# A change to a kernel

A Trainium2 kernel in raw Bass. Each change is traced through the code before it is run; then its result is given, and at the end why.

## The inputs

From the reference program:

~~~python
D_MODEL = 1024
BATCH = 1
SEQ = 512
DEPTH = 2
DEC_BATCH = 8
DEC_SEQ = 8
PAST_LEN = 4096
PAGE_SIZE = 128
POOL_WINDOWS = (2, 4, 8, 16)
POOL_GROUPS = 4
POOL_GW = D_MODEL // 16
POOL_W = POOL_GROUPS * POOL_GW
POOL_KEEP = max(POOL_WINDOWS) - 1
MLA_HEADS = 8
QK_NOPE = D_MODEL // 16
QK_ROPE = D_MODEL // 32
V_HEAD = D_MODEL // 16
Q_LORA = 3 * D_MODEL // 8
KV_LORA = D_MODEL // 4
ROPE_THETA = 10000.0
MLA_SCALE = (QK_NOPE + QK_ROPE) ** -0.5
Q_BLOCK = 128
GM_CHUNK = 128
GM_GROUPS = 4
GM_GC = D_MODEL // 16
GM_W = GM_GROUPS * GM_GC
D_FF = ((8 * D_MODEL // 3 + 255) // 256) * 256
CONV_W = 3
N_GATES = 3
IN_SIZES = (POOL_W, Q_LORA, KV_LORA, QK_ROPE, GM_W, GM_W, N_GATES * D_MODEL)
IN_COLS = sum(IN_SIZES)
IN_SPLITS = tuple(int(v) for v in np.cumsum(IN_SIZES)[:-1])
ALPHA = (2.0 * DEPTH) ** 0.25
BETA = (8.0 * DEPTH) ** -0.25
RMS_EPS = 1e-6
LN_EPS = 1e-5
kernel_name = "hybrid_pool_mla_gmlp_deepnorm_step"
~~~

The reference program's inputs, by name, type and shape:

~~~text
x_prompt: float32 [1, 512, 1024]
x_sample: float32 [8, 8, 1024]
cache_ckv: float32 [2, 320, 128, 256]
cache_kpe: float32 [2, 320, 128, 32]
state_pool: float32 [2, 8, 15, 256]
state_ffn: float32 [2, 8, 2, 5632]
page_table: int32 [8, 32]
w_in: float32 [2, 1024, 4512]
pool_w: float32 [2, 4, 64, 64]
pool_scale: float32 [2, 256]
w_pool_out: float32 [2, 256, 1024]
q_norm_g: float32 [2, 384]
w_uq: float32 [2, 384, 768]
kv_norm_g: float32 [2, 256]
w_uk: float32 [2, 256, 8, 64]
w_uv: float32 [2, 256, 8, 64]
w_mla_out: float32 [2, 512, 1024]
v_norm_g: float32 [2, 256]
v_norm_b: float32 [2, 256]
w_spatial: float32 [2, 4, 128, 128]
b_spatial: float32 [2, 4, 128]
w_gmlp_out: float32 [2, 256, 1024]
w_out: float32 [2, 1024, 1024]
ln1_g: float32 [2, 1024]
ln1_b: float32 [2, 1024]
w_up: float32 [2, 1024, 5632]
conv_w: float32 [2, 3, 5632]
conv_b: float32 [2, 5632]
w_down: float32 [2, 2816, 1024]
ln2_g: float32 [2, 1024]
ln2_b: float32 [2, 1024]
~~~

## The kernel

This version passes the check below. Parts that the changes do not touch are left out, as marked.

~~~python
from contextlib import ExitStack
import concourse.bass as bass
from concourse import mybir
F32 = mybir.dt.float32
F32R = mybir.dt.float32r
I32 = mybir.dt.int32
ALU = mybir.AluOpType
ACT = mybir.ActivationFunctionType
AX = mybir.AxisListType
P = 128
D = 1024
DT = D // P
SEQ = 512
DB, DS = 8, 8
NS = DB * DS
T = SEQ + NS
HT = T // 2
DEPTH = 2
PAGES = 32
WINDOWS = (2, 4, 8, 16)
KEEP = max(WINDOWS) - 1
HEADS, NOPE, ROPE, VH = 8, 64, 32, 64
QL, KL = 384, 256
QT, KT = QL // P, KL // P
FF = 2816
FT = FF // P
FH = FT // 2
SCALE = float((NOPE + ROPE) ** -0.5)
ALPHA = float((2.0 * DEPTH) ** 0.25)
RMS_EPS, LN_EPS = 1e-6, 1e-5
NEG = -1.0e30
KR0 = 256 + QL + KL
UV0 = KR0 + ROPE
GATE0 = UV0 + 512
EXTP = KEEP + SEQ
EXTS = KEEP + DS
EXT = EXTP + DB * EXTS
CVP, CVS = 2 + SEQ, 2 + DS
CV = CVP + DB * CVS
# ... lines 40 to 46 stand in the diff
UW = FH * P
WSTEP = 128
M_IN, M_UQ, M_MIX, M_OUT, M_FFN = 0, 6, 10, 34, 38
M_HALF = FH + DT // 2
NM = M_FFN + 2 * M_HALF
C_PS, C_QG, C_KG, C_VG, C_VB, C_1G, C_1B, C_2G, C_2B = 0, 2, 5, 7, 9, 11, 19, 27, 35
C_CW, C_CB = 43, 43 + 3 * 2 * FT
NPAR = C_CB + 2 * FT
N_STORES = 15
N_MEET = 6
CONST_COLS = [("ident", 128), ("rot", 128), ("cos", T), ("sin", T), ("triu", 128), ("cmask", 128),
# ... lines 58 to 69 stand in the diff
        top = [0]
        def region(nbytes):
            base = top[0]
            top[0] += (nbytes + 31) // 32 * 32
            return base
        r_x = region(DT * TB)
        r_xs = region(2 * DT * TB)
        r_m = region(2 * FH * TB)
        r_y = region(4 * TB)
        r_z = region(11 * TB)
        r_q = region(18432)
# ... lines 81 to 87 stand in the diff
            return nc.alloc_sbuf_tensor_at("m_" + name, shape, dt, offset=base + offset, align_bytes=4)
        X = at("X", [P, DT, T], F32, r_x)
        XH = at("XH", [P, DT, T], F32R, r_xs)
        XL = at("XL", [P, DT, T], F32R, r_xs + DT * TB)
        LSQ = at("LSQ", [P, DT, T], F32, r_xs + DT * TB)
        Z = at("Z", [P, 10, T], F32, r_z)
        XIO = at("XIO", [P, 5, D], F32, r_z)
        SQ = at("SQ", [P, 7, T], F32, r_xs)
        T1 = at("T1", [P, 2, EXT], F32, r_xs + 7 * TB)
        T2 = at("T2", [P, 2, EXT], F32, r_xs + 7 * TB + 2 * EXT * 4)
        DD = at("DD", [P, 2, T], F32, r_xs + 7 * TB + 4 * EXT * 4)
        PTO = at("PTO", [P, 2, 256], F32, r_xs + 9 * TB + 4 * EXT * 4)
        CQH = at("CQH", [P, QT, T], F32R, r_xs)
        CQL = at("CQL", [P, QT, T], F32R, r_xs + 3 * TB)
        QR = at("QR", [64, 4, T], F32, r_xs + 6 * TB)
        ROT = at("ROT", [P, T], F32, r_xs + 10 * TB)
        WUKN = at("WUKN", [P, KT, 512], F32, r_xs + 11 * TB)
        WKZH = at("WKZH", [P, 2, KL], F32R, r_xs + 30784)
        WKZL = at("WKZL", [P, 2, KL], F32R, r_xs + 32832)
# ... lines 107 to 109 left out
        CKH = at("CKH", [P, KT, T], F32R, r_m + 12 * TB)
        CKL = at("CKL", [P, KT, T], F32R, r_m + 14 * TB)
        KPF = at("KPF", [64, T], F32, r_m + 16 * TB)
        OAC = at("OAC", [P, DB, KL], F32, r_m + 17 * TB)
        CKS = at("CKS", [P, KT, NS], F32, r_m + 17 * TB + 8192)
        VN = at("VN", [NS, KL], F32, r_m + 17 * TB + 8704)
        o = r_m
        EX = at("EX", [P, 2, EXT], F32, o); o += 2 * EXT * 4
        RS = at("RS", [P, 3, T], F32, o); o += 3 * TB
# ... lines 119 to 123 left out
        STN = at("STN", [DB * KEEP, 256], F32, o); o += 1024
        BSP = at("BSP", [P, 2, P], F32, o); o += 1024
        PWB = at("PWB", [P, 2, P], F32, o); o += 1024
        assert o <= r_m + 12 * TB
# ... lines 128 to 144 stand in the diff
        NMX = at("NMX", [P, DB, 5], F32, o); o += DB * 5 * 4
        SU = at("SU", [P, DB, 4], F32, o); o += DB * 16
        AL = at("AL", [P, DB, 4], F32, o); o += DB * 16
        LR = at("LR", [P, DB], F32, o); o += DB * 4
# ... lines 149 to 154 left out
        o = r_xs
# ... lines 156 to 158 left out
        WUKH = at("WUKH", [P, KT, 512], F32R, o); o += 4096
        WUKL = at("WUKL", [P, KT, 512], F32R, o); o += 4096
        assert o <= r_xs + 2 * DT * TB
        KNH = at("KNH", [P, 4, SEQ], F32R, r_z)
# ... lines 163 to 167 left out
        MAX = at("MAX", [P, 2, 16, 2], F32, r_t + 4096)
        SUM = at("SUM", [P, 2, 16, 2], F32, r_t + 4096 + 256)
# ... lines 170 to 178 left out
        RN = at("RN", [P, T], F32, r_q + TB)
        FTS = at("FTS", [18, 2 * FH, P], F32, r_q + 2 * TB)
        SF = at("SF", [16, 2 * FF], F32, r_z)
        SFT = at("SFT", [P, 2 * FT, 16], F32, r_z + 22528)
        o = r_z
# ... lines 184 to 187 left out
        HX = at("HX", [P, T], F32, o); o += TB
        assert o <= r_z + 22528
        HH = at("HH", [P, FH, T], F32R, r_m)
        HL = at("HL", [P, FH, T], F32R, r_m + FH * TB)
        WS = at("WS", [P, 2, UW], F32, r_w)
        WH = at("WH", [P, 2, UW], F32R, r_w + 2 * UW * 4)
        WL = at("WL", [P, 2, UW], F32R, r_w + 4 * UW * 4)
        CST = at("CST", [P, CONST_W], F32, r_c)
# ... lines 196 to 205 stand in the diff
            col += n
        IDR = at("IDR", [P, P], F32R, r_q + 16384)
        CM3 = at("CM3", [P, 384], F32R, r_q + 16896)
        PS = ctx.enter_context(nc.psum_tensor("PS", [P, 8, 512], F32))
        CREDIT = {
            "w_lo": 2, "mm_done0": 1, "mm_done1": 1, "mm_free0": 1, "mm_free1": 1,
            "n_lo": DT, "pv_mm": RAWS, "o_acc": 1,
# ... lines 213 to 216 left out
        S = {}
        for names in (
                "w_landed0 w_landed1 w_hi w_lo",
                "mm_done0 mm_done1 mm_free0 mm_free1",
                "met_pe met_act met_dve past",
                "consts params par_mm table idx_ready x_in x_mm x_ready x_hi x_lo y_mm y_tok y_stored "
                "stored",
                "n_xs n_sum n_xc n_sq n_ss n_var n_std n_xn n_x n_hi n_lo",
                "pw_zero br_in qkv_sq v_sum v_centred v_sq ss br_var br_std v_scaled v_norm v_turned vt",
                "st_mm st_ev ws_mm wx8 bd_mm bdw dd ya_mm ya tl pool_tail pto sp_mm",
# ... lines 227 to 233 stand in the diff
                "a_s_mm a_max a_exp a_turned a_pt0 a_pt1 a_pv a_yb yt_mm yb_hi yb_lo",
                "xr_hi xr_lo y_hi y_lo m_sum m_hi m_lo",
                "sf_in sf_turned sft e_prefix0 e_prefix1 e_free0 e_free1 c_ready silu h_ready h_hi h_lo "
                "ft_mm ft_ev",
        ):
# ... lines 239 to 242 left out
        def landings(l, slot, u):
            return l * len(range(slot, NU2, RAWS)) + len(range(slot, u, RAWS))
        def meet(e, mine, l, k):
            e.drain().then_inc(S[mine], 1)
            for other in ("met_pe", "met_act", "met_dve"):
                e.wait_ge(S[other], l * N_MEET + k + 1)
# ... lines 249 to 253 left out
        def pair(par, rows=slice(0, P)):
            return PS[rows, 2 * par:2 * par + 2, 0:HT]
        def packed(par):
# ... lines 257 to 263 left out
        def _(sp):
# ... lines 265 to 272 left out
            sp.dma_start(CST[:, :], consts).then_inc(S["consts"], 16)
            sp.dma_start(XIO[:, 0:4, :], x_prompt.rearrange("o (k p) d -> p (o k) d", p=P))\
                .then_inc(S["x_in"], 16)
            sp.dma_start(XIO[0:NS, 4, :], x_sample.rearrange("b t d -> (b t) d"))\
                .then_inc(S["x_in"], 16)
            for l in range(DEPTH):
# ... lines 279 to 289 left out
            sp.wait_ge(S["y_stored"], 32)
        @block.gpsimd
        def _(pool):
            for name, n in CREDIT.items():
# ... lines 294 to 321 stand in the diff
        @block.scalar
        def _(act):
            def copy(out, in_):
# ... lines 325 to 329 left out
            act.dma_start(PTB[:, :], page_table.rearrange("b n -> (b n)").partition_broadcast(P))\
                .then_inc(S["table"], 16)
            for ll in range(DEPTH):
                row = 0
                for w in (pool_scale, q_norm_g, kv_norm_g, v_norm_g, v_norm_b, ln1_g, ln1_b, ln2_g, ln2_b):
                    n = w.shape[1] // P
                    act.dma_start(NPT[row:row + n, ll, 0, :], w[ll].rearrange("(n p) -> n p", p=P))\
                        .then_inc(S["params"], 16)
                    row += n
                taps = conv_w[ll].rearrange("k (n p) -> (k n) p", p=P)
                act.dma_start(NPT[:, ll, 1, :], taps[0:P]).then_inc(S["params"], 16)
                act.dma_start(NPT[0:4, ll, 2, :], taps[P:P + 4]).then_inc(S["params"], 16)
# ... lines 342 to 349 left out
            def norm(n, g0, b0):
# ... lines 351 to 355 left out
                for k in range(DT):
                    act.wait_ge(S["n_xn"], n * DT + k + 1)
                    nc.scalar.activation(X[:, k, :], X[:, k, :], ACT.Identity, bias=PAR[:, b0 + k:b0 + k + 1],
                                         scale=PAR[:, g0 + k:g0 + k + 1]).then_inc(S["n_x"], 1)
                    act.wait_ge(S["n_x"], n * DT + k + 1)
                    copy(XH[:, k, :], X[:, k, :]).then_inc(S["n_hi"], 1)
            for l in range(DEPTH):
# ... lines 363 to 386 left out
                for i in range(2):
                    ins = nc.scalar.activation(Z[:, 8 + i, :], Z[:, 8 + i, :], ACT.Identity,
                                               bias=PAR[:, C_VB + i:C_VB + i + 1],
                                               scale=PAR[:, C_VG + i:C_VG + i + 1])
                ins.then_inc(S["v_norm"], 1)
# ... lines 392 to 399 left out
                for i in range(2):
                    ins = nc.scalar.activation(h2(YA[:, i, :]), pair(i), ACT.Copy,
                                               scale=PAR[:, C_PS + i:C_PS + i + 1])
                ins.then_inc(S["ya"], 1)
# ... lines 404 to 418 left out
                act.wait_ge(S["kpe"], l + 1)
# ... lines 420 to 428 left out
                for h in range(2):
                    ins = copy(WUKT[:, 2 * h:2 * h + 2, :], PS[:, h, :].rearrange("p (n c) -> p n c", n=2))
                ins.then_inc(S["wukt"], 1)
# ... lines 432 to 436 left out
                copy(KTO[0:NS, 4, :], PS[0:NS, 7, 4 * ROPE:5 * ROPE]).then_inc(S["cto"], 1)
# ... lines 438 to 441 left out
                for dst, src in ((o_ckv_s, CTO), (o_kpe_s, KTO)):
                    act.dma_start(dst[bass.ds(l, 1)].rearrange("o b t c -> (o b t) c"), src[0:NS, 4, :])\
                        .then_inc(S["stored"], 16)
                copy(VN[:, :], CTO[0:NS, 4, :])
                act.wait_ge(S["wukt"], l + 1)
                act.wait_ge(S["wk_zero"], l + 1)
                with act.Fori(0, 4) as i:
                    act.wait_ge(S["qs_mm"], CREDIT["qs_mm"] + l * 4 + i)
                    for e in range(2):
                        half = slice(64 * e, 64 * e + 64)
                        ins = copy(WKZH[half, e, :],
                                   WUKT[half, bass.ds(i, 1), :].rearrange("p o c -> p (o c)"))
                    ins.then_inc(S["ws_hi"], 1)
                act.wait_ge(S["stored"], (l * N_STORES + 7) * 16)
                past(act)
                meet(act, "met_act", l, 2)
                act.dma_start(WUK2[:, :, :], w_uk[bass.ds(l, 1)].rearrange("o (k p) h n -> p (o k) (h n)", p=P))\
# ... lines 459 to 465 stand in the diff
                copy(PT[0:NS, :, :], PS[0:NS, 6, :].rearrange("p (t q) -> p t q", t=4)).then_inc(S["in_pt"], 1)
                def keys(u):
                    for half in range(2):
                        act.wait_ge(S["kt_mm"], (l * NU2 + u) * 4 + 2 * half + 1)
                        copy(KT2[:, half, 0, :], PS[:, 2 + 2 * half, :]).then_inc(S["kt_act"], 1)
                def probs(u):
                    act.wait_ge(S["p_turned"], l * NU2 + u + 1)
                    act.wait_ge(S["pv_mm"], CREDIT["pv_mm"] + l * NU2 + u)
                    if u == 0:
                        act.wait_ge(S["in_pv"], l + 1)
                    copy(PT[:, :, :], PS[:, 6, :].rearrange("p (j q) -> p j q", j=4)).then_inc(S["pt_ev"], 1)
# ... lines 477 to 484 stand in the diff
                    keys(u)
                    if u >= 1:
                        probs(u - 1)
                    exponentials(u)
                probs(NU2 - 1)
                act.wait_ge(S["cdf"], l + 1)
                nc.scalar.activation(CEX[:, :, :], CDF[:, :, :], ACT.Exp).then_inc(S["cex"], 1)
# ... lines 492 to 494 left out
                meet(act, "met_act", l, 3)
# ... lines 496 to 499 left out
                copy(IDR[:, :], C["ident"])
                for z in (0, 2):
                    nc.scalar.activation(CM3[:, z * P:(z + 1) * P], C["ident"], ACT.Copy, scale=0.0)
                copy(CM3[:, P:2 * P], C["cmask"]).then_inc(S["pre_hi"], 1)
# ... lines 504 to 511 left out
                def exponentials(u):
                    n = (u % 4 + 1) * P
                    act.wait_ge(S["a_max"], l * 16 + u + 1)
                    for e in range(2):
                        slot = 2 * (u % 2) + e
                        act.wait_ge(S["a_turned"], CREDIT["a_turned"] + l * 32 + 2 * u + e - 3)
                        nc.scalar.activation(PP[:, slot, 0:n], PS[:, slot, 0:n], ACT.Exp,
                                             bias=MAX[:, 1, u, e:e + 1], scale=SCALE,
                                             accum_out=SUM[:, 0, u, e:e + 1]).then_inc(S["a_exp"], 1)
# ... lines 521 to 579 left out
                for hf in range(2):
# ... lines 581 to 583 left out
                    for q, (t0, t1) in enumerate(((0, 8), (8, 16), (16, 22))):
                        act.wait_ge(S["ft_mm"], CREDIT["ft_mm"] + (l * 2 + hf) * 3 + q + 1)
                        bank = 4 + 2 * (q % 2)
                        for h in range(2):
                            a, z = t0 + 4 * h, min(t0 + 4 * h + 4, t1)
                            ins = copy(FTS[:, a:z, :], PS[0:18, bank + h, 0:(z - a) * P]
                                       .rearrange("p (n c) -> p n c", n=z - a))
                        ins.then_inc(S["ft_ev"], 1)
                    act.wait_ge(S["ft_ev"], CREDIT["ft_ev"] + (l * 2 + hf) * 3 + 3)
                    for par in range(2):
                        src = FTS[:, par * FH:(par + 1) * FH, :].rearrange("p n c -> p (n c)")
                        for dst, rows in ((o_ffn_p, slice(0, 2)), (o_ffn_s, slice(2, 18))):
                            act.dma_start(
                                dst[bass.ds(l, 1), :, :, bass.ds(hf * (FH * P) + par * FF, FH * P)]
                                .rearrange("o b k c -> (o b k) c"), src[rows]).then_inc(S["stored"], 16)
# ... lines 599 to 611 left out
        def _(pe):
# ... lines 613 to 630 left out
            def tile_of(l, u, wpar, m, par, kts, xh, xl, w=None, rows=P, parts=None, before=0, at0=0):
# ... lines 632 to 634 left out
                project(par, kts, w, xh, xl, rows, parts, before, at0).then_inc(S[f"mm_done{par}"], 1)
# ... lines 636 to 650 left out
            ident = C["ident"]
            pe.wait_ge(S["consts"], 16)
# ... lines 653 to 667 left out
            for l in range(DEPTH):
# ... lines 669 to 730 left out
                for u in range(2):
# ... lines 732 to 734 left out
                    for j in range(2):
                        tile_of(l, U_UQ + u, u, M_UQ + 2 * u + 1, j, QT, of(CQH), of(CQL),
                                w=lambda part, k: part[:, u, k * 384 + 256 + j * 64:k * 384 + 256 + (j + 1) * 64],
                                rows=64)
# ... lines 739 to 754 left out
                pe.wait_ge(S["kpe"], l + 1)
                for tt in range(5):
                    n = P if tt < 4 else NS
                    bank = 2 + tt // 2 if tt < 4 else 6
                    for ct in range(KT):
                        at0 = (tt % 2) * 256 + ct * P if tt < 4 else ct * P
                        pe.transpose(PS[0:n, bank, at0:at0 + P], Z[:, 3 + ct, tt * P:tt * P + n], ident)
                    mm = pe.transpose(PS[0:n, 7, tt * ROPE:(tt + 1) * ROPE], Z[0:ROPE, 5, tt * P:tt * P + n],
                                      ident[0:ROPE, 0:ROPE])
# ... lines 764 to 766 left out
                with pe.Fori(0, 4) as i:
# ... lines 768 to 770 left out
                    for e in range(2):
                        pe.matmul(PS[:, 5, e * NS:(e + 1) * NS], C["sel"][0:64, e * P:(e + 1) * P],
                                  tile(QPE, i)[:, SEQ:T], start=True, stop=True)
                        for ct in range(KT):
                            c = slice(ct * P, (ct + 1) * P)
                            mm = three(PS[:, 4, (2 * e + ct) * NS:(2 * e + ct + 1) * NS],
                                       WKZH[:, e, c], WKZL[:, e, c], qh, ql, True, True)
# ... lines 778 to 784 stand in the diff
                mm.then_inc(S["in_mm"], 1)
                def turn_keys(u):
                    pe.wait_ge(S[f"g_landed{u % RAWS}"], 32 * landings(l, u % RAWS, u + 1))
                    for half in range(2):
                        for ct in range(KT):
                            for j in range(4):
                                c = j * KL + ct * P
# ... lines 792 to 820 stand in the diff
                    for j in range(4):
                        for half in range(2):
                            mm = pe.matmul(PS[64 * half:64 * half + 64, 7, 0:KL], PT[:, j, 64 * half:64 * half + 64],
# ... lines 824 to 843 stand in the diff
                values(NU2 - 1)
                pe.wait_ge(S["cmb"], l + 1)
                pe.matmul(PS[:, 0, 0:2 * DB], C["swap"], CMB[:, :, :].rearrange("p a b -> p (a b)"), start=True, stop=True)\
                    .then_inc(S["sw_mm"], 1)
                pe.wait_ge(S["dg"], l + 1)
                for ct in range(KT):
                    for b in range(DB):
                        mm = pe.matmul(PS[:, 4 + ct, b * NS:(b + 1) * NS], OAC[:, b, ct * P:(ct + 1) * P], DG[:, b, :],
                                       start=True, stop=True)
                    mm.then_inc(S["ol_mm"], 1)
                meet(pe, "met_pe", l, 3)
                pe.wait_ge(S["pre_lo"], 2 * l + 1)
                for i in range(4):
                    for ct in range(KT):
                        c = slice(i * P, (i + 1) * P)
                        mm = three(PS[:, i, :], WUKH[:, ct, c], WUKL[:, ct, c],
                                   CKH[:, ct, 0:SEQ], CKL[:, ct, 0:SEQ], ct == 0, ct == KT - 1)
# ... lines 861 to 978 left out
            pe.wait_ge(S["n_lo"], CREDIT["n_lo"] + 2 * DEPTH * DT)
# ... lines 980 to 988 left out
        def _(dve):
# ... lines 990 to 994 left out
            def norm(n):
# ... lines 996 to 999 left out
                for k in range(DT):
                    dve.scalar_tensor_tensor(out=h2(X[:, k, :]), in0=pair(2), scalar=-1.0 / D,
                                             in1=h2(X[:, k, :]), op0=ALU.mult, op1=ALU.add)\
                        .then_inc(S["n_xc"], 1)
                dve.wait_ge(S["n_ss"], n + 1)
                dve.tensor_scalar(h2(RN[:, :]), pair(3), 1.0 / D, LN_EPS, ALU.mult, ALU.add)\
# ... lines 1006 to 1009 left out
                for k in range(DT):
                    dve.tensor_tensor(X[:, k, :], X[:, k, :], RN[:, :], ALU.mult).then_inc(S["n_xn"], 1)
                    if k >= 2:
                        split(k - 2)
                split(DT - 2)
                split(DT - 1)
            dve.wait_ge(S["table"], 16)
# ... lines 1017 to 1033 stand in the diff
                dve.tensor_copy(PARS[:, ll, C_CW:C_CW + P], PS[:, 4 + ll, P:2 * P])
                ins = dve.tensor_copy(PARS[:, ll, C_CW + P:NPAR], PS[:, 4 + ll, 2 * P:2 * P + 48])
            ins.then_inc(S["idx_ready"], 1)
            for k in range(DT):
# ... lines 1038 to 1045 left out
            for l in range(DEPTH):
                dve.tensor_copy(PAR[:, :], PARS[:, bass.ds(l, 1), :].rearrange("p o n -> p (o n)"))
# ... lines 1048 to 1063 left out
                for i in range(2):
                    ins = dve.scalar_tensor_tensor(out=h2(Z[:, 8 + i, :]), in0=pair(2), scalar=-1.0 / 256,
                                                   in1=h2(Z[:, 8 + i, :]), op0=ALU.mult, op1=ALU.add)
                ins.then_inc(S["v_centred"], 1)
                dve.wait_ge(S["ss"], l + 1)
                for k, (bank, n, eps) in enumerate(((0, QL, RMS_EPS), (1, KL, RMS_EPS), (3, 256, LN_EPS))):
                    ins = dve.tensor_scalar(h2(RS[:, k, :]), pair(bank), 1.0 / n, eps, ALU.mult, ALU.add)
                ins.then_inc(S["br_var"], 1)
                dve.wait_ge(S["st_mm"], l + 1)
                for i in range(2):
                    ins = dve.tensor_copy(seqs(EX[:, i, EXTP:EXT], EXTS)[:, :, 0:KEEP],
                                          PS[:, 4, i * P:i * P + 120].rearrange("p (b k) -> p b k", b=DB))
                ins.then_inc(S["st_ev"], 1)
# ... lines 1077 to 1086 left out
                for i in range(2):
                    ins = dve.tensor_tensor(Z[:, 8 + i, :], Z[:, 8 + i, :], RS[:, 2, :], ALU.mult)
                ins.then_inc(S["v_scaled"], 1)
                dve.wait_ge(S["bd_mm"], l + 1)
                dve.tensor_tensor(BDW[:, :, :], PS[0:NS, 4, 0:256].rearrange("p (g c) -> p g c", g=4),
                                  C["bmask"][0:NS, :].rearrange("p (o c) -> p o c", o=1).to_broadcast([NS, 4, NS]),
                                  ALU.mult).then_inc(S["bdw"], 1)
# ... lines 1094 to 1107 left out
                for i in range(2):
                    for e, src in ((0, T1), (1, T2)):
# ... lines 1110 to 1113 left out
                        ins = dve.scalar_tensor_tensor(
# ... lines 1115 to 1118 left out
                ins.then_inc(S["dd"], 1)
                dve.drain()
                for i in range(2):
                    ins = dve.tensor_copy(T1[:, i, 0:DB * KEEP].rearrange("p (b k) -> p b k", b=DB),
                                          seqs(EX[:, i, EXTP:EXT], EXTS)[:, :, DS:EXTS])
                ins.then_inc(S["tl"], 1)
# ... lines 1125 to 1129 left out
                for i in range(2):
                    for e in range(2):
                        half = slice(64 * e, 64 * e + 64)
                        g = 2 * i + e
                        bias = BSP[half, i, :].rearrange("p (o t) -> p o t", o=1)
# ... lines 1135 to 1151 left out
                dve.tensor_tensor(Z[:, 5, :], Z[:, 5, :], ROT[:, :], ALU.add).then_inc(S["kpe"], 1)
# ... lines 1153 to 1174 left out
                with dve.Fori(0, 4) as i:
                    dve.wait_ge(S["ws_hi"], l * 4 + i + 1)
                    for e in range(2):
                        half = slice(64 * e, 64 * e + 64)
                        ins = lo(WKZL[half, e, :], WUKT[half, bass.ds(i, 1), :].rearrange("p o c -> p (o c)"),
                                 WKZH[half, e, :])
                    ins.then_inc(S["ws_lo"], 1)
                    dve.wait_ge(S["qs_mm"], CREDIT["qs_mm"] + l * 4 + i + 1)
                    for e in range(2):
                        for ct in range(KT):
                            dst = QSF[:, ct, :].rearrange("p (b h t) -> p b h t", b=DB, h=HEADS)
                            dst = dst[:, :, bass.ds(2 * i + e, 1), :].rearrange("p b o t -> p b (o t)")
                            c = (2 * e + ct) * NS
                            dve.tensor_copy(dst, PS[:, 4, c:c + NS].rearrange("p (b t) -> p b t", b=DB))
                        dst = QSP[:, :].rearrange("p (b h t) -> p b h t", b=DB, h=HEADS)
                        dst = dst[:, :, bass.ds(2 * i + e, 1), :].rearrange("p b o t -> p b (o t)")
                        ins = dve.tensor_copy(dst, PS[:, 5, e * NS:(e + 1) * NS]
                                              .rearrange("p (b t) -> p b t", b=DB))
                    ins.then_inc(S["qs_ev"], 1)
                meet(dve, "met_dve", l, 2)
                dve.memset(OAC[:, :, :], 0.0)
# ... lines 1196 to 1205 stand in the diff
                def by_half(e, tensor):
                    return tensor[64 * e:64 * e + 64]
                for e in range(2):
                    dve.tensor_copy(by_half(e, NMX)[:, e::2, 0], by_half(e, MXI)[:, :])
                def keys(u):
                    for half in range(2):
                        dve.wait_ge(S["kt_mm"], (l * NU2 + u) * 4 + 2 * half + 2)
                        dve.tensor_copy(KT2[:, half, 1, :], PS[:, 3 + 2 * half, :]).then_inc(S["kt_dve"], 1)
# ... lines 1214 to 1220 stand in the diff
                    dve.wait_ge(S["s_exp"], l * NU2 + u + 1)
                    dve.wait_ge(S["pv_mm"], CREDIT["pv_mm"] + l * NU2 + u + 1)
                    dve.wait_ge(S["o_acc"], CREDIT["o_acc"] + l * NU2 + u)
                    al = AL[:, b, j:j + 1]
                    dve.scalar_tensor_tensor(out=LR[:, b:b + 1], in0=LR[:, b:b + 1], scalar=al, in1=SU[:, b, j:j + 1],
                                             op0=ALU.mult, op1=ALU.add)
                    dve.scalar_tensor_tensor(out=OAC[:, b, :], in0=OAC[:, b, :], scalar=al, in1=PS[:, 7, 0:KL],
                                             op0=ALU.mult, op1=ALU.add).then_inc(S["o_acc"], 1)
                keys(0)
                maximum(0)
                dve.wait_ge(S["in_exp"], (l + 1) * 4)
# ... lines 1232 to 1241 stand in the diff
                    maximum(u)
                    accumulate(u - 1)
                accumulate(NU2 - 1)
                dve.tensor_copy(CMB[:, 0, :], NMX[:, :, 4])
# ... lines 1246 to 1255 left out
                dve.tensor_tensor(CDF[:, 0, :], CEX[:, 0, :], CMB[:, 1, :], ALU.mult)
                dve.tensor_tensor(CDF[:, 1, :], CEX[:, 1, :], swapped[:, 1, :], ALU.mult)
# ... lines 1258 to 1291 left out
                def weighted(u):
# ... lines 1293 to 1297 left out
                    dve.tensor_tensor(YBT[:, qt, i * P:(i + 1) * P].rearrange("p (e v) -> p e v", e=2),
                                      PS[:, 7, qt * P:(qt + 1) * P].rearrange("p (e v) -> p e v", e=2),
                                      SUM[:, 1, u, :].rearrange("p (e o) -> p e o", o=1).to_broadcast([P, 2, VH]),
                                      ALU.mult).then_inc(S["a_yb"], 1)
# ... lines 1302 to 1318 left out
                with dve.Fori(0, DT) as i:
# ... lines 1320 to 1339 left out
                    dve.tensor_tensor(MX[:, :], MX[:, :], MT[:, :], ALU.add).then_inc(S["m_sum"], 1)
# ... lines 1341 to 1346 left out
                with dve.Fori(0, DT // 2) as i:
                    for par in range(2):
                        dve.wait_ge(S[f"mm_done{par}"], CREDIT[f"mm_done{par}"] + l * NM + M_OUT + i + 1)
                        x = tile(X, 2 * i + par)
                        dve.scalar_tensor_tensor(out=h2(x), in0=h2(x), scalar=ALPHA, in1=pair(par),
                                                 op0=ALU.mult, op1=ALU.add).then_inc(S[f"mm_free{par}"], 1)
# ... lines 1353 to 1359 left out
                def up_tile(hf, j, width):
                    n0 = (l * 2 + hf) * FH + j
                    u0 = l * NU + U_FFN + U_HALF * hf + 2 * j
                    for par in range(2):
# ... lines 1364 to 1380 left out
                        dve.scalar_tensor_tensor(out=cc, in0=e[:, 0:CV - 2], scalar=tap(0), in1=cc,
                                                 op0=ALU.mult, op1=ALU.add).then_inc(S[f"e_free{par}"], 1)
# ... lines 1383 to 1418 left out
def _constants():
    import numpy as np
    c = {name: np.zeros((P, n), np.float32) for name, n in CONST_COLS}
    p, t = np.arange(P), np.arange(T)
    c["ident"][:] = np.eye(P)
    c["ones"][:] = 1.0
    for d in range(P):
        if d % ROPE < ROPE // 2:
            c["rot"][d + ROPE // 2, d] = -1.0
        else:
            c["rot"][d - ROPE // 2, d] = 1.0
    pos = np.where(t < SEQ, t, PAGES * 128 + (t - SEQ) % DS).astype(np.float32)
    half = ROPE // 2
    inv = np.float32(10000.0) ** (-np.arange(half, dtype=np.float32) / np.float32(half))
    ang = (pos[None, :] * inv[p % half][:, None]).astype(np.float32).astype(np.float64)
    c["cos"][:], c["sin"][:] = np.cos(ang), np.sin(ang)
    c["triu"][:] = p[:, None] <= p[None, :]
    c["cmask"][:] = np.where(p[None, :] <= p[:, None], 0.0, NEG)
    s = np.arange(NS)
    c["two_i"][:] = p[:, None] % NS == s[None, :]
    c["bmask"][0:NS] = s[:, None] // DS == s[None, :] // DS
    c["rep8"][0:DS] = np.arange(DS)[:, None] == s[None, :] % DS
    for e in range(2):
        c["sel"][0:64, e * P:(e + 1) * P] = np.arange(64)[:, None] == 32 * e + p[None, :] % 32
    for i in range(2):
        w = np.where(p < 64, WINDOWS[2 * i], WINDOWS[2 * i + 1])[:, None]
        c["ramp"][:, 16 * i:16 * i + 16] = w / np.minimum(np.arange(16)[None, :] + 1, w)
        c["invw"][:, i:i + 1] = 1.0 / w
    c["swap"][:] = p[:, None] == (p[None, :] + 64) % P
    b = 2 * np.arange(4)[None, :, None] + p[:, None, None] // 64
    allowed = (s[None, None, :] // DS == b) & (s[None, None, :] % DS <= (p % DS)[:, None, None])
    c["maskn"][:] = np.where(allowed, 0.0, NEG).reshape(P, 4 * NS)
    c["pmod"][:, 0] = p % 32
    c["residual"][:] = [ALPHA, 1.0]
    return np.concatenate([c[name] for name, _ in CONST_COLS], axis=1)
def _weight_units(w):
    import numpy as np
    out = np.zeros((DEPTH, NU, P, UW), np.float32)
    def put(l, u, *blocks):
        blocks = [b.reshape(-1, P, b.shape[1]).transpose(1, 0, 2) for b in blocks]
        flat = np.concatenate(blocks, axis=1).reshape(P, -1)
        out[l, u, :, 0:flat.shape[1]] = flat
    for l in range(DEPTH):
        w_in = w["w_in"][l]
        for m in range(7):
            put(l, U_IN + m, w_in[:, m * P:(m + 1) * P])
        put(l, U_IN + 7, np.tile(w_in[:, KR0:KR0 + ROPE], (1, 4)))
        for m in range(4):
            put(l, U_IN + 8 + m, w_in[:, UV0 + m * P:UV0 + (m + 1) * P])
        heads = w["w_uq"][l].reshape(QL, HEADS, NOPE + ROPE)
        for u in range(2):
            four = heads[:, 4 * u:4 * u + 4]
            put(l, U_UQ + u, np.concatenate([four[:, :, 0:NOPE].reshape(QL, 256),
                                             four[:, :, NOPE:].reshape(QL, 128)], axis=1))
        for i in range(DT):
            c = slice(i * P, (i + 1) * P)
            for g in range(3):
                put(l, U_MIX + 4 * i + g, w_in[:, GATE0 + g * D + i * P:GATE0 + g * D + (i + 1) * P])
            put(l, U_MIX + 4 * i + 3, w["w_pool_out"][l][:, c], w["w_mla_out"][l][:, c], w["w_gmlp_out"][l][:, c])
            put(l, U_OUT + i, w["w_out"][l][:, c])
        for hf in range(2):
            u0 = U_FFN + U_HALF * hf
            for j in range(FH):
                for par in range(2):
                    c0 = par * FF + hf * (FH * P) + j * P
                    put(l, u0 + 2 * j + par, w["w_up"][l][:, c0:c0 + P])
# ... lines 1485 to 1491 stand in the diff
         (DEPTH, DB, DS, ROPE), (DEPTH, 1, KEEP, 256), (DEPTH, DB, KEEP, 256), (DEPTH, 1, 2, 2 * FF),
         (DEPTH, DB, 2, 2 * FF), (DEPTH, DB, DS, 256)]
def kernel(**inputs):
    import numpy as np
    import concourse.bacc as bacc
# ... lines 1497 to 1505 stand in the diff
        args.append(nc.dram_tensor(f"in_{name}", a.shape, mybir.dt.from_np(a.dtype), kind="ExternalInput").ap())
    for i, shape in enumerate(_OUTS):
        args.append(nc.dram_tensor(f"out_{i}", shape, F32, kind="ExternalOutput").ap())
    build(nc, *args)
    r = run_bass_kernel_spmd(nc, [arrays], core_ids=[0])
    return tuple(r.results[0][f"out_{i}"] for i in range(len(_OUTS)))
~~~

## The check

Each version is built for the chip and then run in the instruction-level simulator with its race detector on. The run must end, and the outputs must be finite and agree with the reference within bounds. A version can fail by a data race, a semaphore race, a deadlock, NaN or inf, wrong values, a read of memory that it has not written, or a refusal by the build. The simulator fills memory that was never written with NaN and refuses most reads of bytes that still belong to an earlier tile. The race detector takes semaphore waits and drains, with what follows from them, as order. Queue order serves between TensorE's matmuls and transposes, except in the row-tile case below; on another engine it does not order a compute instruction's write after an earlier compute instruction's read, whatever the distance. It also counts as data races, when nothing orders them, two engines on one PSUM bank and 32-partition quadrant, reads included; two matmuls from different row tiles of one tiling mode into one bank and quadrant; and two Pool instructions in which different Q7 cores both read or both write the same 16 partitions, the cores being counted from each operand's start partition. A wait on an engine's compute instruction covers its earlier compute instructions. Most reads of SBUF or PSUM bytes last written under another tensor's name are refused, padding included.

## Change 1, to the kernel above

~~~diff
--- before.py
+++ after.py
@@ -40,7 +40,8 @@
 GP = 4
 NG = PAGES // GP
 NU2 = DB * NG // 2
-RAWS = 5
+RAWS = 4
+ROW = 4 * KL + P
 U_IN, U_UQ, U_MIX, U_OUT, U_FFN = 0, 12, 14, 46, 54
 U_HALF = 2 * FH + DT
 NU = U_FFN + 2 * U_HALF
@@ -58,12 +59,12 @@
               ("two_i", 64), ("bmask", 64), ("ones", 128), ("sel", 256), ("swap", 128), ("rep8", 64),
               ("ramp", 32), ("invw", 2), ("maskn", 256), ("pmod", 1), ("residual", 2)]
 CONST_W = sum(n for _, n in CONST_COLS)
-def build(nc, x_prompt, x_sample, cache_ckv, cache_kpe, state_pool, state_ffn, page_table,
+def build(nc, x_prompt, x_sample, cache_rows, state_pool, state_ffn, page_table,
           pool_w, pool_scale, q_norm_g, kv_norm_g, w_uk, w_uv, v_norm_g, v_norm_b, w_spatial, b_spatial,
           ln1_g, ln1_b, conv_w, conv_b, ln2_g, ln2_b, w_units, consts,
           y_prompt, y_sample, o_ckv_p, o_kpe_p, o_ckv_s, o_kpe_s, o_pool_p, o_pool_s,
           o_ffn_p, o_ffn_s, o_gv):
-    n_pool = cache_ckv.shape[1]
+    n_pool = cache_rows.shape[1] // 32
     ctx = ExitStack()
     with ctx:
         TB = T * 4
@@ -81,7 +82,7 @@
         r_w = region(6 * UW * 4)
         r_c = region(CONST_W * 4)
         r_p = region(3 * NPAR * 4)
-        r_i = region(4 * 64 * 4)
+        r_i = region(2 * 64 * 4)
         r_t = region(4608)
         base = (nc.sbuf_base + 31) // 32 * 32
         def at(name, shape, dt, offset):
@@ -128,17 +129,16 @@
         YA = at("YA", [P, 2, T], F32, r_y)
         YC = at("YC", [P, 2, T], F32, r_y + 2 * TB)
         YL = at("YL", [P, 4, T], F32R, r_y)
-        CTO = at("CTO", [P, 5, KL], F32, r_z + 6 * TB)
-        KTO = at("KTO", [P, 5, ROPE], F32, r_z + 6 * TB + 5 * KL * 4)
+        CTO = at("CTO", [P, 5, KL], F32, r_m + 17 * TB)
+        KTO = at("KTO", [P, 5, ROPE], F32, r_m + 17 * TB + 5 * KL * 4)
         OLS = at("OLS", [P, KT, 512], F32, r_q)
         WUKT = at("WUKT", [P, 4, KL], F32, r_q + 4096)
         WUV = at("WUV", [P, KT, 512], F32, r_q + 8192)
         QSF = at("QSF", [P, KT, 512], F32, r_q + 12288)
         QSP = at("QSP", [P, 512], F32, r_q + 16384)
-        RAW = [at(f"RAW{n}", [P, 2, 4 * KL], F32, r_xs + 8192 * n if n < 4 else r_z + 16384) for n in range(RAWS)]
-        PT = at("PT", [P, 4, P], F32, r_xs + 32768)
+        RAW = [at(f"RAW{n}", [P, 2, ROW], F32, r_z + 6 * TB if n == 0 else r_xs + 2 * ROW * 4 * (n - 1)) for n in range(RAWS)]
         KT2 = at("KT2", [P, 2, KT, 512], F32, r_z)
-        KPT = at("KPT", [P, 2, 2, GP, P], F32, r_z + 8192)
+        PT = at("PT", [P, 4, P], F32, r_z + 8192)
         DG = at("DG", [P, DB, NS], F32, r_z)
         PRB = at("PRB", [P, 512], F32, r_t)
         o = r_t + 2048
@@ -196,10 +196,9 @@
         PARS = at("PARS", [P, 2, NPAR], F32, r_p)
         PAR = at("PAR", [P, NPAR], F32, r_p + 2 * NPAR * 4)
         IDXS = at("IDXS", [P, 2, DB * NG], I32, r_i)
-        IDXK = at("IDXK", [P, 2, DB * NG], I32, r_i + 512)
         NPT = at("NPT", [P, 2, 3, P], F32, r_xs)
         PTB = at("PTB", [P, DB * PAGES], I32, r_xs + 3072)
-        PTF = at("PTF", [P, 2, 2, DB * NG], F32, r_xs + 4096)
+        PTF = at("PTF", [P, 2, DB * NG], F32, r_xs + 4096)
         col, C = 0, {}
         for name, n in CONST_COLS:
             C[name] = CST[:, col:col + n]
@@ -227,7 +226,7 @@
                 "wuk_in wuk_turned wukt wuv_in cq_hi cq_lo ck_hi kr_rot kpe qn_hi qn_lo rq_mm rq_ev "
                 "qpe ck_turned cto",
                 "wk_zero ws_hi ws_lo qs_mm qs_ev",
-                "g_landed0 g_landed1 g_landed2 g_landed3 g_landed4 kp_landed0 kp_landed1",
+                "g_landed0 g_landed1 g_landed2 g_landed3",
                 "in_mm in_max in_exp in_turned in_pt in_pv in_set kt_mm kt_act kt_dve s_mm s_max s_exp p_turned "
                 "pt_ev pv_mm o_acc cmb sw_mm cdf cex dg ol_mm ols",
                 "wuk2_in pre_hi pre_lo kn_mm kn_hi kn_lo v_mm v_ev",
@@ -294,28 +293,24 @@
                 pool.sem_inc(S[name], n)
             for l in range(DEPTH):
                 for other in ("met_pe", "met_act", "met_dve"):
-                    pool.wait_ge(S[other], l * N_MEET + 3)
+                    pool.wait_ge(S[other], l * N_MEET + 2)
                 past(pool)
                 for u in range(NU2):
                     b, j = u // 4, u % 4
+                    if u == 1:
+                        for other in ("met_pe", "met_act", "met_dve"):
+                            pool.wait_ge(S[other], l * N_MEET + 3)
+                    if 2 <= u < RAWS:
+                        pool.wait_ge(S["s_mm"], l * NU2 + u - 1)
                     pool.wait_ge(S["pv_mm"], CREDIT["pv_mm"] + l * NU2 + u - RAWS + 1)
                     past(pool)
                     for half in range(2):
                         g = b * NG + half * 4 + j
                         pool.indirect_dma_start(
                             RAW[u % RAWS][:, half, :], None,
-                            cache_ckv.rearrange("l n (p j) c -> (l n p) (j c)", j=4),
+                            cache_rows.rearrange("l n c -> (l n) c"),
                             bass.IndirectOffsetOnAxis(ap=IDXS[:, l, g:g + 1], axis=0))\
                             .then_inc(S[f"g_landed{u % RAWS}"], 16)
-                    if j == 0:
-                        for half in range(2):
-                            for pg in range(GP):
-                                g = b * NG + half * 4 + pg
-                                pool.indirect_dma_start(
-                                    KPT[:, b % 2, half, pg, :], None,
-                                    cache_kpe.rearrange("l n r t -> (l n r) t"),
-                                    bass.IndirectOffsetOnAxis(ap=IDXK[:, l, g:g + 1], axis=0))\
-                                    .then_inc(S[f"kp_landed{b % 2}"], 16)
                 for n in range(RAWS):
                     pool.wait_ge(S[f"g_landed{n}"], 32 * landings(l, n, NU2))
                 past(pool)
@@ -459,7 +454,7 @@
                     .then_inc(S["wuk2_in"], 16)
                 act.wait_ge(S["in_max"], l * 4 + 4)
                 for t in range(4):
-                    nc.scalar.activation(PRB[:, t * NS:(t + 1) * NS], PS[:, 0, t * NS:(t + 1) * NS], ACT.Exp,
+                    nc.scalar.activation(PRB[:, t * NS:(t + 1) * NS], PS[:, 7, t * NS:(t + 1) * NS], ACT.Exp,
                                          bias=MXI[:, t:t + 1], scale=-1.0,
                                          accum_out=SUI[:, t:t + 1]).then_inc(S["in_exp"], 1)
                 act.wait_ge(S["in_turned"], l + 1)
@@ -477,8 +472,9 @@
                 def exponentials(u):
                     b, j = u // 4, u % 4
                     act.wait_ge(S["s_max"], l * NU2 + u + 1)
-                    nc.scalar.activation(PRB[:, :], PS[:, 0, :], ACT.Exp, bias=NMX[:, b, j + 1:j + 2], scale=-1.0,
-                                         accum_out=SU[:, b, j:j + 1])
+                    nc.scalar.activation(PRB[:, :].rearrange("p (j k x) -> p k j x", j=4, k=2),
+                                         PS[:, 0:2, 0:256].rearrange("p k (j x) -> p k j x", j=4), ACT.Exp,
+                                         bias=NMX[:, b, j + 1:j + 2], scale=-1.0, accum_out=SU[:, b, j:j + 1])
                     nc.scalar.activation(AL[:, b, j:j + 1], NMX[:, b, j:j + 1], ACT.Exp,
                                          bias=NMX[:, b, j + 1:j + 2], scale=-1.0).then_inc(S["s_exp"], 1)
                 for u in range(NU2):
@@ -778,7 +774,7 @@
                     mm.then_inc(S["qs_mm"], 1)
                 meet(pe, "met_pe", l, 2)
                 for t in range(4):
-                    out, q = PS[:, 0, t * NS:(t + 1) * NS], slice(t * P, (t + 1) * P)
+                    out, q = PS[:, 7, t * NS:(t + 1) * NS], slice(t * P, (t + 1) * P)
                     for ct in range(KT):
                         pe.matmul(out, QSF[:, ct, q], CKS[:, ct, :], start=(ct == 0), stop=False)
                     mm = pe.matmul(out, QSP[0:ROPE, q], KPF[0:ROPE, SEQ:T], start=False, stop=True)
@@ -792,29 +788,33 @@
                                 mm = pe.transpose(PS[:, 2 + 2 * half + ct, j * P:(j + 1) * P],
                                                   RAW[u % RAWS][:, half, c:c + P], ident)
                             mm.then_inc(S["kt_mm"], 1)
+                def rope_scores(u, pages):
+                    q = slice(u // 4 * 64, (u // 4 + 1) * 64)
+                    for s in pages:
+                        rows = slice(32 * s, 32 * s + 32)
+                        for half in range(2):
+                            out = PS[64 * half:64 * half + 64, s // 2, 0:256].rearrange("p (j s m) -> p j s m", j=4, s=2)
+                            pe.matmul(out[:, :, s % 2, :], QSP[rows, q],
+                                      RAW[u % RAWS][rows, half, 4 * KL:ROW].rearrange("p (j m) -> p j m", j=4),
+                                      start=True, stop=False)
+                def nope_scores(u, ct):
+                    q = slice(u // 4 * 64, (u // 4 + 1) * 64)
+                    for k in range(2):
+                        for half in range(2):
+                            keys = KT2[:, half, ct, :].rearrange("p (j s m) -> p j s m", j=4, s=4)
+                            mm = pe.matmul(PS[64 * half:64 * half + 64, k, 0:256], QSF[:, ct, q], keys[:, :, 2 * k:2 * k + 2, :],
+                                           start=False, stop=(ct == KT - 1))
+                    return mm
                 def turn_probs(u):
                     pe.wait_ge(S["s_exp"], l * NU2 + u + 1)
                     for j in range(4):
                         mm = pe.transpose(PS[:, 6, j * P:(j + 1) * P], PRB[:, j * P:(j + 1) * P], ident)
                     mm.then_inc(S["p_turned"], 1)
                 def scores(u):
-                    b, j = u // 4, u % 4
-                    q = slice(b * 64, (b + 1) * 64)
-                    rows = slice(32 * j, 32 * j + 32)
-                    out = [PS[0:64, 0, :], PS[64:P, 0, :]]
                     pe.wait_ge(S["kt_act"], (l * NU2 + u) * 2 + 2)
-                    for half in range(2):
-                        pe.matmul(out[half], QSF[:, 0, q], KT2[:, half, 0, :], start=True, stop=False)
+                    nope_scores(u, 0)
                     pe.wait_ge(S["kt_dve"], (l * NU2 + u) * 2 + 2)
-                    for half in range(2):
-                        pe.matmul(out[half], QSF[:, 1, q], KT2[:, half, 1, :], start=False, stop=False)
-                    if j == 0:
-                        pe.wait_ge(S[f"kp_landed{b % 2}"], (l * (DB // 2) + b // 2 + 1) * 2 * GP * 16)
-                    for half in range(2):
-                        mm = pe.matmul(out[half].rearrange("p (j g m) -> p j g m", j=4, g=GP), QSP[rows, q],
-                                       KPT[rows, b % 2, half, :, :].rearrange("p g (j m) -> p j g m", j=4),
-                                       start=False, stop=True)
-                    mm.then_inc(S["s_mm"], 1)
+                    nope_scores(u, 1).then_inc(S["s_mm"], 1)
                 def values(u):
                     pe.wait_ge(S["pt_ev"], l * NU2 + u + 1)
                     pe.wait_ge(S["o_acc"], CREDIT["o_acc"] + l * NU2 + u)
@@ -824,20 +824,25 @@
                                            RAW[u % RAWS][:, half, j * KL:(j + 1) * KL], start=(j == 0), stop=(j == 3))
                     mm.then_inc(S["pv_mm"], 1)
                 turn_keys(0)
+                rope_scores(0, (0, 2))
                 pe.wait_ge(S["in_exp"], (l + 1) * 4)
                 for t in range(4):
                     mm = pe.transpose(PS[0:NS, 6, t * P:(t + 1) * P], PRB[:, t * NS:(t + 1) * NS], ident)
                 mm.then_inc(S["in_turned"], 1)
+                rope_scores(0, (1, 3))
                 scores(0)
                 pe.wait_ge(S["in_pt"], l + 1)
-                pe.wait_ge(S["kt_act"], l * NU2 * 2 + 2)
                 for t in range(4):
-                    mm = pe.matmul(PS[:, (7, 1, 2, 4)[t], 0:KL], PT[0:NS, t, :], VN[:, :], start=True, stop=True)
+                    mm = pe.matmul(PS[:, 7 - t // 2, t % 2 * KL:(t % 2 + 1) * KL], PT[0:NS, t, :], VN[:, :], start=True, stop=True)
                 mm.then_inc(S["in_pv"], 1)
-                pe.wait_ge(S["in_set"], l + 1)
                 for u in range(1, NU2):
                     turn_keys(u)
+                    pe.wait_ge(S["s_exp"], l * NU2 + u)
+                    rope_scores(u, (0, 2))
+                    if u == 1:
+                        pe.wait_ge(S["in_set"], l + 1)
                     turn_probs(u - 1)
+                    rope_scores(u, (1, 3))
                     scores(u)
                     values(u - 1)
                 turn_probs(NU2 - 1)
@@ -1017,17 +1022,14 @@
             dve.wait_ge(S["consts"], 16)
             for r in range(GP):
                 quad = slice(32 * r, 32 * r + 32)
-                dve.tensor_copy(PTF[quad, 0, 0, :], PTB[quad, :].rearrange("p (n r) -> p n r", r=GP)[:, :, r])
-                dve.tensor_copy(PTF[quad, 0, 1, :].rearrange("p (a s) -> p a s", s=GP),
-                                PTB[quad, :].rearrange("p (a j s) -> p a j s", j=4, s=GP)[:, :, r, :])
+                dve.tensor_copy(PTF[quad, 0, :], PTB[quad, :].rearrange("p (n r) -> p n r", r=GP)[:, :, r])
             dve.drain()
             for ll in range(1, -1, -1):
-                dve.tensor_scalar(PTF[:, ll, :, :], PTF[:, 0, :, :], 32.0, C["pmod"], ALU.mult, ALU.add)
-                dve.drain()
-            dve.tensor_scalar(PTF[:, 1, :, :], PTF[:, 1, :, :], float(n_pool * 32), None, ALU.add)
+                dve.tensor_scalar(PTF[:, ll, :], PTF[:, 0, :], 32.0, C["pmod"], ALU.mult, ALU.add)
+                dve.drain()
+            dve.tensor_scalar(PTF[:, 1, :], PTF[:, 1, :], float(n_pool * 32), None, ALU.add)
             dve.drain()
-            dve.tensor_copy(IDXS[:, :, :], PTF[:, :, 0, :])
-            dve.tensor_copy(IDXK[:, :, :], PTF[:, :, 1, :])
+            dve.tensor_copy(IDXS[:, :, :], PTF[:, :, :])
             for ll in range(DEPTH):
                 dve.wait_ge(S["par_mm"], ll + 1)
                 dve.tensor_copy(PARS[:, ll, 0:C_CW], PS[:, 4 + ll, 0:C_CW])
@@ -1196,10 +1198,10 @@
                 dve.memset(LR[:, :], 0.0)
                 dve.memset(NMX[:, :, :], -NEG)
                 dve.wait_ge(S["in_mm"], l + 1)
-                dve.tensor_tensor(PS[:, 0, 0:4 * NS], PS[:, 0, 0:4 * NS], C["maskn"], ALU.add)
+                dve.tensor_tensor(PS[:, 7, 0:4 * NS], PS[:, 7, 0:4 * NS], C["maskn"], ALU.add)
                 dve.drain()
                 for t in range(4):
-                    out = PS[:, 0, t * NS:(t + 1) * NS]
+                    out = PS[:, 7, t * NS:(t + 1) * NS]
                     dve.tensor_scalar(out, out, -SCALE, None, ALU.mult, ALU.min,
                                       accum_out=MXI[:, t:t + 1]).then_inc(S["in_max"], 1)
                 dve.drain()
@@ -1214,7 +1216,7 @@
                 def maximum(u):
                     b, j = u // 4, u % 4
                     dve.wait_ge(S["s_mm"], l * NU2 + u + 1)
-                    dve.tensor_scalar(PS[:, 0, :], PS[:, 0, :], -SCALE, NMX[:, b, j:j + 1], ALU.mult, ALU.min,
+                    dve.tensor_scalar(PS[:, 0:2, 0:256], PS[:, 0:2, 0:256], -SCALE, NMX[:, b, j:j + 1], ALU.mult, ALU.min,
                                       accum_out=NMX[:, b, j + 1:j + 2]).then_inc(S["s_max"], 1)
                 def accumulate(u):
                     b, j = u // 4, u % 4
@@ -1232,10 +1234,10 @@
                 for e in range(2):
                     dve.tensor_copy(by_half(e, LR)[:, e::2], by_half(e, SUI)[:, :])
                 dve.wait_ge(S["in_pv"], l + 1)
-                for t in range(4):
+                for k in range(2):
                     for e in range(2):
-                        ins = dve.tensor_copy(by_half(e, OAC)[:, 2 * t + e, :],
-                                              by_half(e, PS)[:, (7, 1, 2, 4)[t], 0:KL])
+                        dve.tensor_copy(by_half(e, OAC)[:, 4 * k + e:4 * k + e + 3:2, :],
+                                        by_half(e, PS)[:, 7 - k, :].rearrange("p (t c) -> p t c", t=2))
                 dve.drain().then_inc(S["in_set"], 1)
                 for u in range(1, NU2):
                     keys(u)
@@ -1485,7 +1487,7 @@
             for i in range(DT):
                 put(l, u0 + 2 * FH + i, w["w_down"][l][hf * (FH * P):(hf + 1) * (FH * P), i * P:(i + 1) * P])
     return out.reshape(DEPTH * NU, P, UW)
-_INS = ["x_prompt", "x_sample", "cache_ckv", "cache_kpe", "state_pool", "state_ffn", "page_table",
+_INS = ["x_prompt", "x_sample", "cache_rows", "state_pool", "state_ffn", "page_table",
         "pool_w", "pool_scale", "q_norm_g", "kv_norm_g", "w_uk", "w_uv", "v_norm_g", "v_norm_b",
         "w_spatial", "b_spatial", "ln1_g", "ln1_b", "conv_w", "conv_b", "ln2_g", "ln2_b"]
 _OUTS = [(1, SEQ, D), (DB, DS, D), (DEPTH, 4, 128, KL), (DEPTH, 4, 128, ROPE), (DEPTH, DB, DS, KL),
@@ -1497,9 +1499,11 @@
     from concourse.bass_utils import run_bass_kernel_spmd
     nc = bacc.Bacc("TRN2", target_bir_lowering=False, num_devices=1)
     arrays, args = {}, []
-    kpe = np.asarray(inputs["cache_kpe"])
-    kpe = kpe.reshape(DEPTH, -1, 32, 4, ROPE).transpose(0, 1, 4, 3, 2).reshape(DEPTH, -1, ROPE, 128)
-    packed = {"cache_kpe": np.ascontiguousarray(kpe), "w_units": _weight_units({k: np.asarray(v) for k, v in inputs.items()}), "consts": _constants()}
+    ckv, kpe = np.asarray(inputs["cache_ckv"]), np.asarray(inputs["cache_kpe"])
+    rows = np.concatenate([ckv.reshape(DEPTH, -1, 32, 4 * KL),
+                           kpe.reshape(DEPTH, -1, 32, 4, ROPE).transpose(0, 1, 4, 3, 2).reshape(DEPTH, -1, ROPE, P)], axis=3)
+    packed = {"cache_rows": np.ascontiguousarray(rows.reshape(DEPTH, -1, ROW)),
+              "w_units": _weight_units({k: np.asarray(v) for k, v in inputs.items()}), "consts": _constants()}
     for name in _INS + ["w_units", "consts"]:
         a = packed[name] if name in packed else np.ascontiguousarray(inputs[name])
         arrays[f"in_{name}"] = a
~~~

### Trace

1. Hunks in order.
- `RAWS` 5→4; `ROW` = 1152.
- `cache_rows` replaces two inputs; `n_pool` is now its `shape[1]` divided by 32.
- `r_i` is halved.
- CTO and KTO move to `r_m + 17*TB`; the RAW slots widen and move; PT moves to `r_z + 8192`; KPT goes.
- IDXK goes; PTF loses a dimension.
- `g_landed4` and `kp_landed*` go.
- Pool: earlier start, new meet and `s_mm` waits, one gather per half.
- Act: in-batch Exp reads bank 7; cached Exp reads banks 0 and 1.
- PE: in-batch scores go to bank 7; new `rope_scores` and `nope_scores`; in-batch PV goes to banks 7 and 6; `in_set` moves.
- DVE: index build, bank 7, `maximum` over two banks, OAC copy.
- Host: packing of `cache_rows`.

2. SBUF bytes, TB = 2304. A RAW slot is 2·1152·4 = 9216 bytes. RAW0 covers `r_z` 13824..23040 of 25344. RAW1 to RAW3 cover `r_xs` 0..27648 of 36864. PT covers `r_z` 8192..10240, between KT2 and RAW0. IDXS is 2·64·4 = 512 bytes, equal to the new `r_i`. Everything fits.

3. CTO and KTO take 5760 bytes inside OAC's 8192, below CKS. Can `dve.memset(OAC...)` meet a late CTO reader? Act runs `copy(VN, CTO...)` and `wait_ge(S["stored"], (l*N_STORES+7)*16)` before `meet(act, ..., 2)`, and the memset follows `meet(dve, ..., 2)`. Ordered.

4. Gather 0 now starts at meet count `l*6+2` and writes over `Z[:, 6:10]`. The last readers of those tiles are in lines left out; no finding rests on them. RAW1 to RAW3 overlay CQH and QR, and are first written after the `u == 1` wait for count `l*6+3`.

5. Pool counts, NU2 = 32, credit 4, layer 0. u=2 needs `s_mm` ≥ 1 (`scores(0)`); u=3 needs 2. u=4 needs `pv_mm` ≥ 5, that is `values(0)`, the last reader of RAW0, whose increment covers the earlier rope matmuls. u=31 needs 32, `values(27)`, slot 3. PE issues `values(u-4)` well before `turn_keys(u)`, so no cycle forms. Each unit adds 32 to its `g_landed`, matching `32 * landings`. The removed `kp_landed` wait is replaced by the `g_landed` wait in `turn_keys(u)`, which precedes both rope calls.

6. Layout. Row r of a page holds tokens 4r..4r+3 of ckv, then rope dimension r over columns (j, m). The index is page·32 + p%32, with quadrant s holding page s. `QSP[rows, q]` repeats the rope dimensions by `p % 32` through `sel`. Score column in bank k is j·64 + (s%2)·32 + m for page 2k + s%2, in both `rope_scores` and `keys[:, :, 2k:2k+2, :]`. Exp writes PRB column j·128 + k·64 + x, the (j, s, m) order that `values` needs. The indices agree.

7. Banks 7 and 6. In-batch PV waits on `in_pt`, act's copy out of bank 6, which covers act's earlier Exps on bank 7; those followed `in_max`. t=0,1 fill bank 7 and t=2,3 bank 6, each a single start/stop matmul, so nothing accumulates. The copy maps k, e to b = 4k+e and 4k+e+2, equal to 2t+e; the largest slice end is 8. `turn_probs(0)` (bank 6) and `values(0)` (bank 7) come after the `in_set` wait. `turn_keys(1)` now precedes it but touches banks 2 to 5, whose readers were awaited by `kt_act` and `kt_dve` in `scores(0)`. That also covers the removed `kt_act` wait.

8. Banks 0 and 1 across engines. `rope_scores(u, (0, 2))` follows `wait_ge(S["s_exp"], l*NU2 + u)`. That increment sits on the AL activation of unit u-1 and covers the Exp before it, which waited on `s_max`. For u=0 the earlier users precede meet 2. DVE enters only after `s_mm`, act only after `s_max`. No two engines overlap there.

9. Row tiles. s=0 (rows 0–31) and s=2 (rows 64–95) are adjacent but write banks 0 and 1. s=1 (rows 32–63) writes bank 0 again, in the same 32-row by 64-column mode and the same quadrants as s=0. Does a wait order them? For u=0 only `in_exp` lies between, which descends from `in_mm`, issued before s=0. For u≥1 the wait in `turn_probs(u-1)` is `s_exp` ≥ l·32+u, already met. What lies between is four transposes over all 128 rows, in another mode. The check grants queue order from s=0 to a transpose and from the transpose to s=1, and the Trainium skill, "TensorE: Matmul & The Clock Gate", says a transpose is a matmul and matmuls start and end in program order. The chain orders the pair if followed transitively; a pairwise reading would report a race. Possible, not certain.

10. Written-bits, unit 0, bank 0, half 0 (partitions 0–63).
- s=0, `start=True`: bits cleared, columns j·64+0..31 written and set.
- s=1, `start=True` as well: the Trainium skill, "PSUM — Partial Sum Buffer", states that such a matmul clears the bits of the whole 2 KiB bank on the quadrants it writes, leaving data. The s=0 columns keep their rope scores with bits clear; columns j·64+32..63 are set.
- `nope_scores(0, 0)`, `start=False` over 0:256: it overwrites where the bit is clear and adds where it is set. The s=0 rope term is lost; s=1 keeps its term.
- `nope_scores(0, 1)` adds everywhere.
Bank 1 repeats this: s=3 clears the bits of s=2. Half 1, u=16, u=31 and layer 1 behave alike. By that rule half of all cached keys are scored without their rope term, on every schedule. All 256 columns are written, so nothing unwritten is read and the values stay finite.

11. Size of the error. The softmax weights of 2048 of 4096 keys per sequence change at first order, feeding OAC and LR, then `y_sample` and the layer-1 sample outputs. The bounds are not printed; dropping a whole score term is far above rounding level.

12. Operands. Row starts 0, 32, 64, 96 and column starts 0, 64 are tile positions the hardware allows. Each matmul output stays within one bank. `maximum` and Exp have one PSUM tensor input and fp32 outputs. The builder's shape check on a flat 256-column output against a (4, 2, 32) moving operand is not printed.

13. Weighing. No deadlock, overlap or cross-engine conflict was found. The row-tile pair of step 9 would be met first if the intervening transposes did not count as order, but that is uncertain. The loss in step 10 follows from the PSUM page's rule. The forecast is a completed run with finite, wrong sample outputs; a reported race on bank 0 is the second candidate.

Verdict before the run: it gives wrong values (chance of passing: 5 in 100).

### Result

The version failed with a data race.

~~~text
PsumBankConflict: PSUM bank conflict (core 0): PE WRITE(PS) and the earlier PE WRITE(PS) both use PSUM bank 0, partitions 0-31, and nothing orders them: the earlier instruction is PE instruction #947 and engine PE is only synchronized with PE instructions through #930. PSUM collision: two Tensor Engine matmuls from different row tiles (stationary operands at SBUF partitions 0 and 32, tiling mode 32x64) write the same PSUM bank quadrant (partitions 0-63 and 0-63) without ordering. The PE array runs different row tiles of one tiling mode concurrently; on trn2 this is NRT error 1004 (PSUM_COLLISION) at 4 or more fp32 columns per matmul and silently wrong sums at 1-2 columns.
Prior Instruction I-3856 :  PE Matmult out=[dt.float32@PS_set:[[4096, 64], [64, 4], [1, 32]]] in=[dt.float32@m_RAW0_96_set+1024:[[2304, 32], [1, 128]], dt.float32@m_QSP_95_set:[[512, 32], [1, 64]]] start_tensor_calc=True stop_tensor_calc=False tile_size=(32, 64) tile_position=(0, 0) 
Current Instruction I-3865 :  PE Matmult out=[dt.float32@PS_set+32:[[4096, 64], [64, 4], [1, 32]]] in=[dt.float32@m_RAW0_96_set+74752:[[2304, 32], [1, 128]], dt.float32@m_QSP_95_set+16384:[[512, 32], [1, 64]]] start_tensor_calc=True stop_tensor_calc=False tile_size=(32, 64) tile_position=(32, 0) 
~~~

## Trying a fix

Step 9: I-3856 is page 0 (SBUF partition 0), I-3865 page 1 (partition 32), both 32x64 into bank 0; PE is synchronized only through #930. Pages 2 and 3 repeat it. PE must wait on its intervening transposes. Step 10's second `start=True` is mended too.

~~~diff
--- before.py
+++ after.py
@@ -797,5 +797,5 @@
                             pe.matmul(out[:, :, s % 2, :], QSP[rows, q],
                                       RAW[u % RAWS][rows, half, 4 * KL:ROW].rearrange("p (j m) -> p j m", j=4),
-                                      start=True, stop=False)
+                                      start=(s % 2 == 0), stop=False)
                 def nope_scores(u, ct):
                     q = slice(u // 4 * 64, (u // 4 + 1) * 64)
@@ -830,4 +830,5 @@
                     mm = pe.transpose(PS[0:NS, 6, t * P:(t + 1) * P], PRB[:, t * NS:(t + 1) * NS], ident)
                 mm.then_inc(S["in_turned"], 1)
+                pe.wait_ge(S["in_turned"], l + 1)
                 rope_scores(0, (1, 3))
                 scores(0)
@@ -843,4 +844,5 @@
                         pe.wait_ge(S["in_set"], l + 1)
                     turn_probs(u - 1)
+                    pe.wait_ge(S["p_turned"], l * NU2 + u)
                     rope_scores(u, (1, 3))
                     scores(u)
~~~

Each new wait counts an increment on transposes PE issued after pages 0 and 2, so both are complete before pages 1 and 3, and no cycle forms. Act's waits show that neither count carries a credit. Pages 1 and 3 then find their own columns' bits clear, overwrite them, and leave pages 0 and 2 set for accumulation. The remaining risk is the early gather into RAW0, whose earlier readers stand in omitted lines. Chance of passing: 85 in 100.

The patched version passed the check.

The passing run confirms that the waits order the row tiles and that the outputs agree with the reference; the patched version was not run on a chip. The `start` edit was not tested alone. The patch cures the race, but each wait covers the four transposes too. An increment on the last matmul of pages 0 and 2, with PE's wait placed on that count instead, should suffice. For the early gather into RAW0 only the passing run speaks, since the earlier readers of those bytes stand in lines left out.

## Why change 1 failed

The rule is the check's own: queue order serves between TensorE instructions except between two matmuls from different row tiles of one tiling mode into one bank and quadrant, so only a wait or a drain that covers the earlier matmul orders such a pair. The Trainium skill, "PSUM — Partial Sum Buffer", likewise leaves it to software to synchronise row tiles that share a bank. Before the change each unit used one row tile for its rope term, and the chain `s_mm`, `s_max`, `s_exp` stood between units.

The trace in hindsight. Step 9 found the pair and saw that no wait covers it, then softened this: "The chain orders the pair if followed transitively". It let queue order through a transpose carry from one row tile to another. The check excepts such row-tile pairs from queue order and makes no allowance for instructions in between. The pair was therefore unordered on every schedule, and step 13 should have ranked it first: it is met at unit 0, while wrong values are judged after the run.

Step 9 also left out the `in_set` wait that stands between the two calls at u=1. That wait descends from `in_pv`, whose matmuls precede s=0 of that unit, so it does not order the pair either. Step 10 agrees with the written-bit rule, and the patched version changes `start` accordingly, but no run showed its effect alone.

To carry over. When a change makes matmuls from different row tiles of one tiling mode write one PSUM bank and quadrant, look for a semaphore wait or drain that covers the earlier matmul's completion; other TensorE instructions in between do not count as order for the check.
